# A change to a kernel

A Trainium2 kernel in Tile for eight cores. Each change is traced through the code before it is run; then its result is given, and at the end why.

## The inputs

From the reference program:

~~~python
D_MODEL = 1024
BATCH = 1
SEQ = 1024
DEPTH = 1
HEAD_DIM = 64
BLOCK = 128
RMS_EPS = 1e-6
SUBLN_EPS = 1e-5
A_HEADS = 4
A_QK = A_HEADS * 2 * HEAD_DIM
A_WIDTH = A_HEADS * 2 * HEAD_DIM
B_HEADS = 8
B_KV_HEADS = 2
B_GROUP = B_HEADS // B_KV_HEADS
B_WIDTH = B_HEADS * HEAD_DIM
B_KV = B_KV_HEADS * HEAD_DIM
WINDOW = 128
C_HEADS = 8
C_WIDTH = C_HEADS * HEAD_DIM
N_BRANCH = 3
SPLITS = (A_QK, A_QK, A_WIDTH, A_WIDTH,
          B_WIDTH, B_KV, B_KV, B_WIDTH,
          C_WIDTH, C_WIDTH, C_WIDTH, C_HEADS, C_WIDTH,
          N_BRANCH * D_MODEL)
D_IN = sum(SPLITS)
kernel_name = "hybrid_diff_swa_fox_gated_block"
_drawn_inputs = setup_float32
def setup_float32(seed: int = 0) -> dict:
    key = jax.random.key(0)
    ks = jax.random.split(key, 16)
    f32 = jnp.float32
    nrm = lambda k, shape: jax.random.normal(k, shape, dtype=f32)
    return {
        "x": nrm(ks[0], (BATCH, SEQ, D_MODEL)),
        "norm_gain": 1.0 + 0.05 * nrm(ks[1], (DEPTH, D_MODEL)),
        "w_in": nrm(ks[2], (DEPTH, D_MODEL, D_IN)) * D_MODEL ** -0.5,
        "b_forget": 0.1 * nrm(ks[3], (DEPTH, C_HEADS)),
        "lambda_q1": 0.1 * nrm(ks[4], (DEPTH, HEAD_DIM)),
        "lambda_k1": 0.1 * nrm(ks[5], (DEPTH, HEAD_DIM)),
        "lambda_q2": 0.1 * nrm(ks[6], (DEPTH, HEAD_DIM)),
        "lambda_k2": 0.1 * nrm(ks[7], (DEPTH, HEAD_DIM)),
        "subln_gain": 1.0 + 0.05 * nrm(ks[8], (DEPTH, 2 * HEAD_DIM)),
        "sinks": 0.5 * nrm(ks[9], (DEPTH, B_HEADS)),
        "w_up_a": nrm(ks[10], (DEPTH, A_WIDTH, D_MODEL)) * A_WIDTH ** -0.5,
        "w_up_b": nrm(ks[11], (DEPTH, B_WIDTH, D_MODEL)) * B_WIDTH ** -0.5,
        "w_up_c": nrm(ks[12], (DEPTH, C_WIDTH, D_MODEL)) * C_WIDTH ** -0.5,
        "w_o": nrm(ks[13], (DEPTH, D_MODEL, D_MODEL)) * D_MODEL ** -0.5,
        "final_gain": 1.0 + 0.05 * nrm(ks[14], (D_MODEL,)),
    }
def setup_float32(seed=0):
    import zlib
    import numpy as np
    out = dict(_drawn_inputs(seed))
    spreads = {}
    factors = {'b_forget': 5.764,
     'lambda_k1': 7.219,
     'lambda_q2': 7.594,
     'lambda_k2': 2.919,
     'subln_gain': 4.479,
     'sinks': 8.0}
    for name, (base, spread) in spreads.items():
        noise = np.random.default_rng([zlib.crc32(name.encode()), seed]).standard_normal(out[name].shape)
        drawn = base * np.exp(spread * noise) if base else spread * noise
        out[name] = __import__('jax').numpy.asarray(drawn.astype(out[name].dtype))
    for name, factor in factors.items():
        out[name] = (out[name] * factor).astype(out[name].dtype)
    return out
def setup_inputs():
    return {k: jnp.asarray(v).astype(jnp.bfloat16) for k, v in setup_float32(0).items()}
~~~

## The kernel

This version passes the check below.

~~~python
import numpy as np
import ml_dtypes
import concourse.bass as bass
import concourse.tile as tile
from concourse import libnrt, mybir
BF = mybir.dt.bfloat16
F32 = mybir.dt.float32
ALU = mybir.AluOpType
ACT = mybir.ActivationFunctionType
AX = mybir.AxisListType
GROUPS = [list(range(8))]
NEG = -1.0e30
O_QA, O_KA, O_VA, O_GA = 0, 512, 1024, 1536
O_QB, O_KB, O_VB, O_GB = 2048, 2560, 2688, 2816
O_QC, O_KC, O_VC, O_FC, O_GC, O_GM = 3328, 3840, 4352, 4864, 4872, 5384
def input_shard_spec():
    return {"x": (None, ("core_a", "core_b", "hbm"), None)}
def _tables():
    p = np.arange(128)[:, None]
    f = np.arange(128)[None, :]
    rel = np.arange(1024)[None, :] - 896.0
    rel = np.where(rel > p, NEG, rel)
    big = rel.astype(np.float32)
    masks = np.concatenate([np.where(f > p, NEG, 0.0), p <= f], axis=1)
    j = np.arange(256)[None, :]
    dist = p - j + 128
    tb = np.where((dist >= 0) & (dist < 128), -dist, NEG)
    tb0 = tb.copy()
    tb0[:, :128] = NEG
    tabb = np.stack([tb0] + [tb] * 7)
    slope = np.array([[2.0 ** (-2.0 * (r // 2 + 1))] for r in range(8)], np.float32)
    bf = ml_dtypes.bfloat16
    return big, masks.astype(bf), tabb.astype(bf), slope, np.eye(128).astype(bf)
def kernel(tc, ins, outs):
    nc = tc.nc
    big_np, masks_np, tabb_np, slope_np, ident_np = _tables()
    big_d = nc.inline_tensor(big_np, name="c_big")
    masks_d = nc.inline_tensor(masks_np, name="c_masks")
    tabb_d = nc.inline_tensor(tabb_np, name="c_tabb")
    slope_d = nc.inline_tensor(slope_np, name="c_slope")
    ident_d = nc.inline_tensor(ident_np, name="c_ident")
    out = outs[0]
    w_in = ins["w_in"][0].rearrange("(c p) n -> p c n", p=128)
    pid_s = nc.sync.partition_id()
    with (
        tc.sbuf_pool(name="const", bufs=1) as cp,
        tc.sbuf_pool(name="work", bufs=2) as wp,
        tc.psum_pool(name="ps", bufs=1) as pp,
        nc.allow_non_contiguous_dma(reason="column slices"),
        nc.allow_low_precision(reason="bf16 operands"),
    ):
        V, S, G, T = nc.vector, nc.scalar, nc.gpsimd, nc.tensor
        def ct(shape, dt, name, tag=None):
            return cp.tile(shape, dt, name=name, tag=tag or name)
        def after(ins, *others, sync=True):
            cls = mybir.DependencyClass.Sync if sync else mybir.DependencyClass.NoSync
            for o in others:
                tc.add_manual_dep(ins.ins, o.ins.name, mybir.DependencyInfo(cls, mybir.DependencyReason.DATA))
            return ins
        def chain(prev, ins):
            if prev is not None:
                after(ins, prev, sync=False)
            return ins
        x_sb = ct([128, 1024], BF, "x_sb")
        nc.sync.dma_start(out=x_sb[:], in_=ins["x"][0])
        gain = ct([128, 1024], BF, "gain")
        nc.sync.dma_start(out=gain[:], in_=ins["norm_gain"][0].partition_broadcast(128))
        ident = ct([128, 128], BF, "ident")
        nc.gpsimd.dma_start(out=ident[:], in_=ident_d[:, :])
        wv = ct([128, 8, 129], BF, "wv")
        for k, off in enumerate((O_VA, O_VC)):
            nc.sync.dma_start(out=wv[:, :, k * 64:(k + 1) * 64], in_=w_in[:, :, bass.ds(pid_s * 64 + off, 64)])
        nc.sync.dma_start(out=wv[:, :, 128:129], in_=w_in[:, :, bass.ds(pid_s + O_FC, 1)])
        bfor = ct([128, 1], BF, "bfor")
        nc.sync.dma_start(out=bfor[:], in_=ins["b_forget"][0:1, bass.ds(pid_s, 1)].partition_broadcast(128))
        wqk = ct([128, 8, 256], BF, "wqk")
        nc.sync.dma_start(out=wqk[:, :, 0:64], in_=w_in[:, :, bass.ds(pid_s * 64 + O_KA, 64)])
        warm = ct([128, 512], BF, "warm")
        V.memset(warm[:], 0.0)
        ones = ct([128, 128], F32, "ones")
        G.memset(ones[:], 1.0)
        vs = ct([128, 3, 8, 64], BF, "vs")
        mhalf = ct([128, 4], F32, "mhalf")
        G.memset(mhalf[:], -0.5)
        def warmup(count):
            for _ in range(count):
                psw = pp.tile([128, 512], F32, name="sa", tag="sa", bufs=2)
                T.matmul(psw[:], lhsT=warm[:, 0:128], rhs=warm[:], start=True, stop=True)
        warmup(8)
        junk = wp.tile([128, 1024], BF, name="junk", tag="junk", bufs=1)
        ss = ct([128, 2], F32, "ss")
        S.activation(junk[:, 0:512], x_sb[:, 0:512], ACT.Square, accum_out=ss[:, 0:1])
        V.tensor_tensor_reduce(junk[:, 512:1024], x_sb[:, 512:1024], x_sb[:, 512:1024], 1.0, 1024e-6, ALU.mult, ALU.add, ss[:, 1:2])
        ms = ct([128, 1], F32, "ms")
        msl = V.tensor_tensor(ms[:], ss[:, 0:1], ss[:, 1:2], ALU.add)
        xg = wp.tile([128, 1024], BF, name="xg", tag="jk2")
        after(V.tensor_tensor(xg[:], x_sb[:], gain[:], ALU.mult), msl, sync=False)
        rstd = ct([128, 1], F32, "rstd")
        G.tensor_tensor(rstd[:], ms[:], mhalf[:, 0:1], ALU.pow)
        xn = wp.tile([128, 1024], BF, name="xn", tag="jk2")
        for k in range(2):
            V.tensor_scalar(xn[:, k * 512:k * 512 + 512], xg[:, k * 512:k * 512 + 512], rstd[:], 32.0, ALU.mult, ALU.mult)
        ht = ct([128, 8, 128], BF, "ht")
        htf = ht[:].rearrange("p c s -> p (c s)")
        for k, nm in enumerate(("pst", "po", "mm", "mm")):
            pst = pp.tile([128, 256], BF, name=nm, tag=nm, bufs=2 if nm == "mm" else 1)
            for c in range(2):
                T.transpose(pst[:, c * 128:(c + 1) * 128], xn[:, (k * 2 + c) * 128:(k * 2 + c + 1) * 128], ident[:])
            (S.copy if k % 2 else V.tensor_copy)(htf[:, k * 256:k * 256 + 256], pst[:])
        warmup(8)
        hta_t = ct([128, 4, 8, 2, 128], BF, "hta", tag="hta")
        hta = [hta_t[:, k] for k in range(4)]
        hold = ct([128, 1], F32, "hold")
        with tc.collective(replica_groups=GROUPS, shared_outs=[h[:] for h in hta], sems=4) as cc:
            incs = []
            for k in range(4):
                incs.append(cc.remote_dma_broadcast_einops(
                    hta[k][:].rearrange("p r c s -> p r (c s)"), htf[:, k * 256:(k + 1) * 256],
                    remote_sem=cc.sems[k], repeat="R p f -> S p R f"))
            held = tc.keep_in_program_order(G.memset(hold[:], 0.0))
            for k in range(4):
                cc.wait_inc(cc.sems[k], incs[k], acquire=[hta[k][:]])
        def load(dst, src):
            return after(nc.sync.dma_start(out=dst, in_=src), held)
        def hx(sb, c):
            return hta[c // 2][:, sb, c % 2, :]
        for k, off in ((1, O_KC), (2, O_QA), (3, O_QC)):
            load(wqk[:, :, k * 64:(k + 1) * 64], w_in[:, :, bass.ds(pid_s * 64 + off, 64)])
        slope = ct([128, 1], F32, "slope")
        load(slope[:], slope_d[bass.ds(pid_s, 1), :].partition_broadcast(128))
        rel = ct([128, 1024], F32, "rel")
        load(rel[:], big_d[:, :])
        masks = ct([128, 256], BF, "masks")
        load(masks[:], masks_d[:, :])
        maskq, triub = masks[:, 0:128], masks[:, 128:256]
        tabb = ct([128, 256], BF, "tabb")
        load(tabb[:], tabb_d[bass.ds(pid_s, 1), :, :].rearrange("o p n -> (o p) n"))
        sink = ct([128, 8], BF, "sink")
        load(sink[:], ins["sinks"][0].partition_broadcast(128))
        htp = ct([128, 4, 256], BF, "htp")
        for k in range(4):
            nc.sync.dma_start(out=htp[:, k, :], in_=hta[k][:].rearrange("p r c s -> p r (c s)")[:, bass.ds((pid_s + 7) % 8, 1), :].rearrange("p o f -> p (o f)"))
        wkvb = ct([128, 8, 256], BF, "wkvb")
        load(wkvb[:], w_in[:, :, O_KB:O_KB + 256])
        wqb = ct([128, 8, 512], BF, "wqb")
        load(wqb[:], w_in[:, :, O_QB:O_QB + 512])
        wg = ct([128, 8, 576], BF, "wg")
        for k, off in enumerate((O_GA, O_GB, O_GC)):
            load(wg[:, :, 384 + k * 64:448 + k * 64], w_in[:, :, bass.ds(pid_s * 64 + off, 64)])
        for b in (2, 1, 0):
            load(wg[:, :, b * 128:(b + 1) * 128], w_in[:, :, bass.ds(pid_s * 128 + O_GM + b * 1024, 128)])
        wup = {}
        for nm in ("b", "c", "a"):
            wup[nm] = ct([128, 4, 1024], BF, "wup_" + nm)
            load(wup[nm][:], ins["w_up_" + nm][0].rearrange("(c p) n -> p c n", p=128))
        wo = ct([128, 8, 1024], BF, "wo")
        for half in range(2):
            load(wo[:, half * 4:half * 4 + 4, :], ins["w_o"][0].rearrange("(c p) n -> p c n", p=128)[:, half * 4:half * 4 + 4, :])
        lam4 = ct([128, 4, 64], BF, "lam4")
        for k, nm in enumerate(("lambda_q1", "lambda_k1", "lambda_q2", "lambda_k2")):
            load(lam4[:, k, :], ins[nm][0].partition_broadcast(128))
        subg = ct([128, 128], BF, "subg")
        load(subg[:], ins["subln_gain"][0].partition_broadcast(128))
        fgain = ct([128, 1024], BF, "fgain", tag="gain")
        load(fgain[:], ins["final_gain"][:].partition_broadcast(128))
        def mm_tile():
            return pp.tile([128, 512], F32, name="mm", tag="mm", bufs=2)
        fz = ct([128, 8], F32, "fz")
        def sc_tile(nm):
            return pp.tile([128, 512], F32, name=nm, tag=nm, bufs=2)
        psv = [sc_tile(nm)[:].rearrange("p (b n) -> p b n", b=2) for nm in ("sa", "sa", "sc", "sc")]
        for kh in range(4):
            for sb in range(8):
                for c in range(2):
                    T.matmul(psv[sb // 2][:, sb % 2, 0:129], lhsT=hta[kh][:, sb, c, :], rhs=wv[:, kh * 2 + c, :],
                             start=kh == 0 and c == 0 and sb % 2 == 0, stop=kh == 3 and c == 1 and sb % 2 == 1)
        for g in range(4):
            V.tensor_scalar(fz[:, g * 2:g * 2 + 2], psv[g][:, :, 128], bfor[:], None, ALU.add)
            S.copy(vs[:, 0:2, g * 2:g * 2 + 2, :].rearrange("p s b d -> p b s d"),
                   psv[g][:, :, 0:128].rearrange("p b (s d) -> p b s d", s=2))
        with tc.collective(replica_groups=GROUPS, shared_outs=[vs[:, 2]], sems=1, stream="pair") as cc:
            for arm in tc.SwitchCoreId([mybir.EngineType.Pool]):
                peer = libnrt.logical_to_physical_core_id(arm.logical ^ 1, arm.node_id_4)
                sib = libnrt.CoreAddress.from_physical(peer)
                mask = libnrt.get_dma_mask_from_physical(arm.pa.phys, peer)
                cc.remote_dma(vs[:, 2], vs[:, 0], remote_sem=cc.sems[0], pid=sib.pnc, routing_id=sib.rid, dma_engine_mask=mask)
            cc.wait_inc(cc.sems[0], mask.bit_count(), acquire=[vs[:, 2]])
        qT = ct([128, 1024], BF, "qT")
        kT = ct([128, 1024], BF, "kT")
        kts = []
        def qk(half):
            for w, dst in ((0, kT), (128, qT)):
                ps = mm_tile()
                for c in range(8):
                    T.matmul(ps[:].rearrange("p (a b) -> p a b", a=4), lhsT=wqk[:, c, w:w + 128],
                             rhs=hta[c // 2][:, half * 4:half * 4 + 4, c % 2, :], start=c == 0, stop=c == 7)
                if w:
                    S.mul(dst[:, half * 512:half * 512 + 512], ps[:], 0.125)
                else:
                    kts.append(V.tensor_copy(dst[:, half * 512:half * 512 + 512], ps[:]))
        accm = ct([128, 2, 8], F32, "accm")
        rsum = ct([128, 2, 8], F32, "rsum")
        snd = ct([128, 8, 192], BF, "snd")
        mxl = []
        probs = {}
        def scores(i):
            n = (i + 1) * 128
            sr = [wp.tile([128, 1024], F32, name="sr", tag="sr", bufs=3) for _ in range(2)]
            for lo in range(0, n, 512):
                hi = min(n, lo + 512)
                w, last = hi - lo, hi == n
                psa, psc = sc_tile("sa"), sc_tile("sc")
                prev = None
                for ps, r in ((psc, 64), (psa, 0)):
                    prev = chain(prev, T.matmul(ps[:, 0:w], lhsT=qT[r:r + 64, i * 128:(i + 1) * 128], rhs=kT[r:r + 64, lo:hi], start=True, stop=not (last and r)))
                if last:
                    chain(prev, T.matmul(psc[:, w - 128:w], lhsT=ident[:], rhs=maskq, start=False, stop=True))
                for h, ps, bias in ((0, psa, biasa[:, 1024 - n + lo:1024 - n + hi]), (1, psc, cneg[:, lo:hi])):
                    acc = accm[:, h, i:i + 1]
                    mxl.append(V.tensor_tensor_reduce(sr[h][:, lo:hi], ps[:, 0:w], bias, -1.0, acc if lo else 3.0e38, ALU.add, ALU.min, acc))
            for h in range(2):
                pr = wp.tile([128, 1024], BF, name="pr", tag="pr", bufs=3)
                S.activation(pr[:, 0:n], sr[h][:, 0:n], ACT.Exp, bias=accm[:, h, i:i + 1], scale=-1.0, accum_out=rsum[:, h, i:i + 1])
                probs[i, h] = pr
        def attend(i):
            n = (i + 1) * 128
            po = pp.tile([128, 3, 64], F32, name="po", tag="po")
            for h, slots in ((0, ((0, 0), (1, 2))), (1, ((2, 1),))):
                pst = pp.tile([128, 1024], BF, name="pst", tag="pst")
                for j in range(i + 1):
                    T.transpose(pst[:, j * 128:(j + 1) * 128], probs[i, h][:, j * 128:(j + 1) * 128], ident[:])
                pt = wp.tile([128, 1024], BF, name="pt", tag="pt", bufs=3)
                V.tensor_copy(pt[:, 0:n], pst[:, 0:n])
                for k, slot in slots:
                    for j in range(i + 1):
                        T.matmul(po[:, k, :], lhsT=pt[:, j * 128:(j + 1) * 128], rhs=vs[:, slot, j, :], start=j == 0, stop=j == i)
            rc = wp.tile([128, 2], F32, name="rc", tag="rc")
            V.reciprocal(rc[:], rsum[:, :, i])
            V.tensor_scalar(snd[:, i, 0:128].rearrange("p (s d) -> p s d", s=2), po[:, 0:2, :], rc[:, 0:1], None, ALU.mult)
            V.tensor_scalar(snd[:, i, 128:192], po[:, 2, :], rc[:, 1:2], None, ALU.mult)
        gs1 = ct([128, 8, 192], BF, "gs1")
        gs2 = ct([128, 8, 384], BF, "gs2")
        def gab(k):
            ps = pp.tile([128, 2, 192], F32, name="mm", tag="mm", bufs=2)
            for sb in range(2):
                for c in range(8):
                    T.matmul(ps[:, sb, :], lhsT=hx(k * 2 + sb, c), rhs=wg[:, c, 384:576], start=c == 0, stop=c == 7)
            tg = wp.tile([128, 2, 192], BF, name="tg", tag="tg")
            S.activation(tg[:], ps[:], ACT.Tanh, scale=0.5)
            V.scalar_tensor_tensor(gs1[:, k * 2:k * 2 + 2, :], tg[:], 1.0, ps[:], ALU.add, ALU.mult)
        def gm(b, half):
            ps = mm_tile()
            for c in range(8):
                T.matmul(ps[:].rearrange("p (a b) -> p a b", a=4), lhsT=wg[:, c, b * 128:(b + 1) * 128],
                         rhs=hta[c // 2][:, half * 4:half * 4 + 4, c % 2, :], start=c == 0, stop=c == 7)
            S.activation(gs2[:, half * 4:half * 4 + 4, b * 128:(b + 1) * 128],
                         ps[:].rearrange("p (a b) -> p a b", a=4), ACT.Tanh, scale=0.5)
        def proj_bq():
            ps = mm_tile()
            for t in range(4):
                for c in range(8):
                    T.matmul(ps[:, t * 128:(t + 1) * 128], lhsT=wqb[:, c, t * 128:(t + 1) * 128], rhs=ht[:, c, :], start=c == 0, stop=c == 7)
            S.mul(qbT[:].rearrange("p t s -> p (t s)"), ps[:], 0.125)
        def proj_bkv():
            ps = mm_tile()
            for blk, src in ((0, htp[:].rearrange("p k (c s) -> p (k c) s", c=2)), (1, ht[:])):
                for c in range(8):
                    T.matmul(ps[:, blk * 128:(blk + 1) * 128], lhsT=wkvb[:, c, 0:128], rhs=src[:, c, :], start=c == 0, stop=c == 7)
                for c in range(8):
                    T.matmul(ps[:, 256 + blk * 128:256 + (blk + 1) * 128], lhsT=src[:, c, :], rhs=wkvb[:, c, 128:256], start=c == 0, stop=c == 7)
            for kv in range(2):
                for dup in range(2):
                    S.copy(kbT[dup * 64:dup * 64 + 64, kv, :], ps[kv * 64:kv * 64 + 64, 0:256])
            S.copy(vb[:].rearrange("p b k -> p (b k)"), ps[:, 256:512])
        def attend_b(yb_ps, hh):
            pst = pp.tile([128, 1024], BF, name="pst", tag="pst")
            for k in range(8):
                h, blk = hh * 4 + k // 2, k % 2
                T.transpose(pst[:, k * 128:(k + 1) * 128], pb[:, h, blk * 128:(blk + 1) * 128], ident[:])
            ptb = wp.tile([128, 1024], BF, name="pt", tag="pt", bufs=3)
            S.copy(ptb[:], pst[:])
            for k in range(8):
                h, blk = hh * 4 + k // 2, k % 2
                T.matmul(yb_ps[:, h * 64:(h + 1) * 64], lhsT=ptb[:, k * 128:(k + 1) * 128],
                         rhs=vb[:, blk, hh * 64:(hh + 1) * 64], start=blk == 0, stop=blk == 1)
        qbT = ct([128, 4, 128], BF, "qbT")
        kbT = ct([128, 2, 256], BF, "kbT")
        vb = ct([128, 2, 128], BF, "vb")
        qk(0)
        nab = ct([128, 8], F32, "nab")
        V.scalar_tensor_tensor(nab[:], fz[:], -1.0, fz[:], ALU.mult, ALU.min)
        ea = ct([128, 8], F32, "ea")
        S.activation(ea[:], nab[:], ACT.Exp)
        la = ct([128, 8], F32, "la")
        S.activation(la[:], ea[:], ACT.Ln, bias=1.0)
        nlogf = ct([128, 8], F32, "nlogf")
        mz = ct([128, 8], F32, "mz")
        V.tensor_scalar(mz[:], fz[:], 0.0, None, ALU.min)
        after(V.tensor_tensor(nlogf[:], la[:], mz[:], ALU.subtract), kts[0], sync=False)
        lhi = ct([128, 8], BF, "lhi")
        V.tensor_copy(lhi[:], nlogf[:])
        llo = ct([128, 8], BF, "llo")
        V.tensor_tensor(llo[:], nlogf[:], lhi[:], ALU.subtract)
        incl = ct([128, 8], F32, "incl")
        V.tensor_tensor_scan(incl[:], ones[:, 0:8], nlogf[:], 0.0, ALU.mult, ALU.add)
        excl = ct([128, 8], F32, "excl")
        V.tensor_tensor(excl[:], incl[:], nlogf[:], ALU.subtract)
        pse = pp.tile([128, 8], F32, name="po", tag="po")
        T.matmul(pse[:], lhsT=ones[:], rhs=excl[:], start=True, stop=True)
        offc = ct([128, 8], F32, "offc")
        V.tensor_copy(offc[:], pse[:])
        cneg = ct([128, 1024], F32, "cneg")
        for half in range(2):
            ps = sc_tile("sa")
            for b in range(4):
                blk = half * 4 + b
                for k, part in enumerate((lhi, llo)):
                    T.matmul(ps[:, b * 128:(b + 1) * 128], lhsT=part[:, blk:blk + 1].to_broadcast([128, 128]),
                             rhs=triub, start=k == 0, stop=k == 1)
            V.tensor_tensor(cneg[:, half * 512:half * 512 + 512].rearrange("p (b k) -> p b k", b=4),
                            ps[:].rearrange("p (b k) -> p b k", b=4),
                            offc[:, half * 4:half * 4 + 4].unsqueeze(2).to_broadcast([128, 4, 128]), ALU.add)
        biasa = rel
        G.tensor_scalar(rel[:], rel[:], slope[:], None, ALU.mult)
        x4 = ct([128, 1024], BF, "x4")
        after(G.tensor_scalar(x4[:], x_sb[:], 4.0, None, ALU.mult), held, sync=False)
        for i in range(4):
            scores(i)
        qk(1)
        for i in range(4):
            attend(i)
        nsink = ct([128, 8], F32, "nsink")
        G.tensor_scalar(nsink[:], sink[:], -1.0, None, ALU.mult)
        negb = ct([128, 8], F32, "negb")
        rsb = ct([128, 8], F32, "rsb")
        pb = ct([128, 8, 256], BF, "pb")
        biasb = ct([128, 8, 256], BF, "biasb")
        for h in range(8):
            G.tensor_scalar(biasb[:, h, :], tabb[:], 2.0 ** (-(h + 1)), None, ALU.mult)
        def scores_b(t2):
            pl = sc_tile("sa")
            ph = sc_tile("sc")
            for k in range(2):
                t = t2 * 2 + k
                T.matmul(pl[:, k * 256:(k + 1) * 256], lhsT=qbT[0:64, t, :], rhs=kbT[0:64, t2, :], start=True, stop=True)
                T.matmul(ph[:, k * 256:(k + 1) * 256], lhsT=qbT[64:128, t, :], rhs=kbT[64:128, t2, :], start=True, stop=True)
            for k in range(2):
                for base, src in ((0, pl), (1, ph)):
                    h = (t2 * 2 + k) * 2 + base
                    tb = wp.tile([128, 256], F32, name="tb", tag="tb", bufs=2)
                    V.tensor_tensor_reduce(tb[:], src[:, k * 256:(k + 1) * 256], biasb[:, h, :], -1.0, nsink[:, h:h + 1],
                                           ALU.add, ALU.min, negb[:, h:h + 1])
                    S.activation(pb[:, h, :], tb[:], ACT.Exp, bias=negb[:, h:h + 1], scale=-1.0, accum_out=rsb[:, h:h + 1])
        scores(7)
        proj_bq()
        scores(6)
        proj_bkv()
        attend(7)
        gab(0)
        scores_b(0)
        gab(1)
        scores(5)
        attend(6)
        gab(2)
        scores_b(1)
        gab(3)
        scores(4)
        attend(5)
        gm(2, 0)
        attend(4)
        gm(2, 1)
        esk = ct([128, 8], F32, "esk")
        V.tensor_tensor(esk[:], sink[:], negb[:], ALU.add)
        S.activation(esk[:], esk[:], ACT.Exp)
        rb = ct([128, 8], F32, "rb")
        V.tensor_tensor(rb[:], rsb[:], esk[:], ALU.add)
        V.reciprocal(rb[:], rb[:])
        yb_ps = pp.tile([128, 512], F32, name="yb_ps", tag="po")
        attend_b(yb_ps, 0)
        gm(1, 0)
        attend_b(yb_ps, 1)
        ybn = ct([128, 8, 64], BF, "ybn")
        V.tensor_tensor(ybn[:], yb_ps[:].rearrange("p (h d) -> p h d", h=8),
                        rb[:].unsqueeze(2).to_broadcast([128, 8, 64]), ALU.mult)
        gm(1, 1)
        for half in range(2):
            gm(0, half)
        lj = ct([128, 64], F32, "lj")
        ld = ct([128, 2], F32, "ld")
        after(V.tensor_tensor_reduce(lj[:], lam4[:, 0, :], lam4[:, 1, :], 1.0, 0.0, ALU.mult, ALU.add, ld[:, 0:1]), mxl[-1], sync=False)
        V.tensor_tensor_reduce(lj[:], lam4[:, 2, :], lam4[:, 3, :], 1.0, 0.0, ALU.mult, ALU.add, ld[:, 1:2])
        le = ct([128, 2], F32, "le")
        S.activation(le[:], ld[:], ACT.Exp)
        nlam = ct([128, 1], F32, "nlam")
        V.tensor_tensor(nlam[:], le[:, 1:2], le[:, 0:1], ALU.subtract)
        V.tensor_scalar(nlam[:], nlam[:], -0.2, None, ALU.add)
        after(V.tensor_scalar(fgain[:], fgain[:], 8.0, None, ALU.mult), mxl[-1], sync=False)
        sub8 = ct([128, 128], F32, "sub8")
        after(V.tensor_scalar(sub8[:], subg[:], 0.8 * 128.0 ** 0.5, None, ALU.mult), mxl[-1], sync=False)
        def exchange(dst, src):
            with tc.collective(replica_groups=GROUPS, shared_outs=[dst[:]], sems=1) as cc:
                inc = cc.remote_dma_broadcast_einops(dst[:], src[:], remote_sem=cc.sems[0], rearrange="R p S f -> S p R f")
                cc.wait_inc(cc.sems[0], inc, acquire=[dst[:]])
        gr1 = ct([128, 8, 192], BF, "gr1")
        gr2 = ct([128, 8, 384], BF, "gr2")
        rcv = ct([128, 8, 192], BF, "rcv")
        exchange(gr1, gs1)
        exchange(rcv, snd)
        yb = ct([128, 512], BF, "yb")
        V.tensor_tensor(yb[:].rearrange("p (h d) -> p h d", h=8), ybn[:], gr1[:, :, 64:128], ALU.mult)
        sgA = ct([128, 4, 128], BF, "sgA")
        V.tensor_tensor(sgA[:].rearrange("p h (m f) -> p h m f", m=2),
                        gr1[:, :, 0:64].rearrange("p (h m) f -> p h m f", m=2),
                        sub8[:].rearrange("p (m f) -> p m f", m=2).unsqueeze(1).to_broadcast([128, 4, 2, 64]), ALU.mult)
        comb = ct([128, 4, 128], BF, "comb")
        rv = rcv[:, :, 0:128].rearrange("p (h m) f -> p h m f", m=2)
        for k in range(2):
            V.scalar_tensor_tensor(comb[:, :, k * 64:k * 64 + 64], rv[:, :, 1, 64 - k * 64:128 - k * 64], nlam[:],
                                   rv[:, :, 0, k * 64:k * 64 + 64], ALU.mult, ALU.add)
        sq = ct([128, 4, 128], BF, "sq")
        ms4 = ct([128, 4], F32, "ms4")
        for h in range(4):
            V.tensor_tensor_reduce(sq[:, h, :], comb[:, h, :], comb[:, h, :], 1.0, 128e-5, ALU.mult, ALU.add, ms4[:, h:h + 1])
        rs4 = ct([128, 4], F32, "rs4")
        G.tensor_tensor(rs4[:], ms4[:], mhalf[:], ALU.pow)
        exchange(gr2, gs2)
        def flip(nm, y, tag):
            pst = pp.tile([128, 512], BF, name=tag, tag=tag, bufs=2 if tag in ("sa", "sc") else 1)
            for c in range(4):
                T.transpose(pst[:, c * 128:(c + 1) * 128], y[:, c * 128:(c + 1) * 128], ident[:])
            yT = ct([128, 512], BF, "yT" + nm)
            S.copy(yT[:], pst[:])
            return yT
        def up(nm, yT, halves, half):
            for dc in range(4):
                d = (half * 4 + dc) * 128
                for c in range(4):
                    T.matmul(halves[half][:, dc * 128:(dc + 1) * 128], lhsT=wup[nm][:, c, d:d + 128],
                             rhs=yT[:, c * 128:(c + 1) * 128], start=c == 0, stop=c == 3)
        def gate(dst, u, half, b):
            hs = slice(half * 4, half * 4 + 4)
            V.scalar_tensor_tensor(dst[:, hs, :], gr2[:, hs, b * 128:(b + 1) * 128], 1.0,
                                   u[half].rearrange("p (a b) -> p a b", a=4), ALU.add, ALU.mult)
        yc = ct([128, 512], BF, "yc")
        V.tensor_tensor(yc[:].rearrange("p (h d) -> p h d", h=8), rcv[:, :, 128:192], gr1[:, :, 128:192], ALU.mult)
        ya = ct([128, 512], BF, "ya")
        for h in range(4):
            V.scalar_tensor_tensor(ya[:, h * 128:(h + 1) * 128], comb[:, h, :], rs4[:, h:h + 1], sgA[:, h, :], ALU.mult, ALU.mult)
        yTb = flip("b", yb, "po")
        yTc = flip("c", yc, "pst")
        yTa = flip("a", ya, "sc")
        ub = [mm_tile()[:] for _ in range(2)]
        uc = [sc_tile("sa")[:] for _ in range(2)]
        ua = [sc_tile("sc")[:] for _ in range(2)]
        mrg = {nm: ct([128, 8, 128], BF, "mrg" + nm) for nm in "abc"}
        mT = ct([128, 8, 128], BF, "mT", tag="kT")
        for half in range(2):
            up("b", yTb, ub, half)
            gate(mrg["b"], ub, half, 1)
        for half in range(2):
            hs = slice(half * 4, half * 4 + 4)
            up("c", yTc, uc, half)
            gate(mrg["c"], uc, half, 2)
            V.tensor_tensor(mrg["b"][:, hs, :], mrg["b"][:, hs, :], mrg["c"][:, hs, :], ALU.add)
            up("a", yTa, ua, half)
            gate(mrg["a"], ua, half, 0)
            V.tensor_tensor(mT[:, hs, :], mrg["a"][:, hs, :], mrg["b"][:, hs, :], ALU.add)
        og = wp.tile([128, 1024], F32, name="og", tag="ogt", bufs=1)
        oss = ct([128, 2], F32, "oss")
        pso = [mm_tile() for _ in range(2)]
        for half in range(2):
            T.matmul(pso[half][:], lhsT=ident[:], rhs=x4[:, half * 512:(half + 1) * 512], start=True, stop=False)
        for ch in range(2):
            for half in range(2):
                for c in range(ch * 4, ch * 4 + 4):
                    T.matmul(pso[half][:], lhsT=mT[:, c, :], rhs=wo[:, c, half * 512:(half + 1) * 512],
                             start=False, stop=c == 7)
        for half in range(2):
            hs = slice(half * 512, half * 512 + 512)
            S.activation(junk[:, hs], pso[half][:], ACT.Square, scale=0.25, accum_out=oss[:, half:half + 1])
            if half:
                oms = ct([128, 1], F32, "oms")
                omsl = V.scalar_tensor_tensor(oms[:], oss[:, 0:1], 1024e-6, oss[:, 1:2], ALU.add, ALU.add)
            ogl = V.tensor_tensor(og[:, hs], pso[half][:], fgain[:, hs], ALU.mult)
        after(ogl, omsl, sync=False)
        orstd = ct([128, 1], F32, "orstd")
        G.tensor_tensor(orstd[:], oms[:], mhalf[:, 0:1], ALU.pow)
        fin = ct([128, 1024], BF, "fin", tag="qT")
        for k in range(4):
            q = slice(k * 256, (k + 1) * 256)
            if k % 2:
                S.mul(fin[:, q], og[:, q], orstd[:])
            else:
                V.tensor_scalar(fin[:, q], og[:, q], orstd[:], None, ALU.mult)
        every = ct([128, 4, 8, 256], BF, "every", tag="hta")
        parts = ((0, 64, 0), (64, 128, 0), (0, 128, 1), (0, 128, 2), (0, 128, 3))
        with tc.collective(replica_groups=GROUPS, shared_outs=[every[:]], sems=len(parts)) as cc:
            for arm in tc.SwitchCoreId([mybir.EngineType.Pool]):
                rank = arm.logical % 8
                base = arm.logical - rank
                routes = []
                for r in range(8):
                    phys = libnrt.logical_to_physical_core_id(base + r, arm.node_id_4)
                    routes.append((phys, libnrt.CoreAddress.from_physical(phys)))
                p0, root = routes[0]
                for sem, (lo, hi, k) in zip(cc.sems, parts):
                    cc.remote_dma(every[lo:hi, k, rank, :], fin[lo:hi, k * 256:(k + 1) * 256], remote_sem=sem, pid=root.pnc,
                                  routing_id=root.rid, dma_engine_mask=libnrt.get_dma_mask_from_physical(routes[rank][0], p0))
                if rank == 0:
                    total = sum(libnrt.get_dma_mask_from_physical(p, p0).bit_count() for p, _ in routes)
                    for sem, (lo, hi, k) in zip(cc.sems, parts):
                        cc.wait_inc(sem, total, acquire=[every[lo:hi, k]])
        with tc.If(pid_s == 0):
            for lo, hi, k in parts:
                nc.sync.dma_start(out=out[0].rearrange("(r p) f -> p r f", p=128)[lo:hi, :, k * 256:(k + 1) * 256], in_=every[lo:hi, k])
~~~

## The check

Each version is built for the chip and then run in the instruction-level simulator with its race detector on. The run must end, and the outputs must be finite and agree with the reference within bounds. A version can fail by a data race, a semaphore race, a deadlock, NaN or inf, wrong values, a read of memory that it has not written, or a refusal by the build. The simulator fills memory that was never written with NaN and refuses most reads of bytes that still belong to an earlier tile. Tile gives a tile its slot at its first write; tiles of one tag take their slots in the order in which the code first writes them, while other ready work may be reordered; a deadlock over slots is found when the kernel is built.

## Change 1, to the kernel above

~~~diff
--- before.py
+++ after.py
@@ -82,32 +82,33 @@
         vs = ct([128, 3, 8, 64], BF, "vs")
         mhalf = ct([128, 4], F32, "mhalf")
         G.memset(mhalf[:], -0.5)
-        def warmup(count):
+        def warmup(count, prev=None):
             for _ in range(count):
                 psw = pp.tile([128, 512], F32, name="sa", tag="sa", bufs=2)
-                T.matmul(psw[:], lhsT=warm[:, 0:128], rhs=warm[:], start=True, stop=True)
-        warmup(8)
+                prev = chain(prev, T.matmul(psw[:], lhsT=warm[:, 0:128], rhs=warm[:], start=True, stop=True))
+            return prev
+        warmed = warmup(8)
         junk = wp.tile([128, 1024], BF, name="junk", tag="junk", bufs=1)
         ss = ct([128, 2], F32, "ss")
         S.activation(junk[:, 0:512], x_sb[:, 0:512], ACT.Square, accum_out=ss[:, 0:1])
-        V.tensor_tensor_reduce(junk[:, 512:1024], x_sb[:, 512:1024], x_sb[:, 512:1024], 1.0, 1024e-6, ALU.mult, ALU.add, ss[:, 1:2])
-        ms = ct([128, 1], F32, "ms")
-        msl = V.tensor_tensor(ms[:], ss[:, 0:1], ss[:, 1:2], ALU.add)
-        xg = wp.tile([128, 1024], BF, name="xg", tag="jk2")
-        after(V.tensor_tensor(xg[:], x_sb[:], gain[:], ALU.mult), msl, sync=False)
+        V.tensor_tensor_reduce(junk[:, 512:1024], x_sb[:, 512:1024], x_sb[:, 512:1024], 1.0 / 1024.0, 1e-6, ALU.mult, ALU.add, ss[:, 1:2])
         rstd = ct([128, 1], F32, "rstd")
-        G.tensor_tensor(rstd[:], ms[:], mhalf[:, 0:1], ALU.pow)
-        xn = wp.tile([128, 1024], BF, name="xn", tag="jk2")
-        for k in range(2):
-            V.tensor_scalar(xn[:, k * 512:k * 512 + 512], xg[:, k * 512:k * 512 + 512], rstd[:], 32.0, ALU.mult, ALU.mult)
+        S.activation(rstd[:], ss[:, 0:1], ACT.Sqrt, bias=ss[:, 1:2], scale=1.0 / 1024.0)
+        V.reciprocal(rstd[:], rstd[:])
+        xn = wp.tile([128, 1024], BF, name="xn", tag="jk2", bufs=1)
+        for k in range(4):
+            q = slice(k * 256, k * 256 + 256)
+            V.scalar_tensor_tensor(xn[:, q], x_sb[:, q], rstd[:], gain[:, q], ALU.mult, ALU.mult)
         ht = ct([128, 8, 128], BF, "ht")
         htf = ht[:].rearrange("p c s -> p (c s)")
         for k, nm in enumerate(("pst", "po", "mm", "mm")):
             pst = pp.tile([128, 256], BF, name=nm, tag=nm, bufs=2 if nm == "mm" else 1)
             for c in range(2):
-                T.transpose(pst[:, c * 128:(c + 1) * 128], xn[:, (k * 2 + c) * 128:(k * 2 + c + 1) * 128], ident[:])
-            (S.copy if k % 2 else V.tensor_copy)(htf[:, k * 256:k * 256 + 256], pst[:])
-        warmup(8)
+                warmed = chain(warmed, T.transpose(pst[:, c * 128:(c + 1) * 128], xn[:, (k * 2 + c) * 128:(k * 2 + c + 1) * 128], ident[:]))
+            evac = (S.copy if k % 2 else V.tensor_copy)(htf[:, k * 256:k * 256 + 256], pst[:])
+        warmup(8, warmed)
+        pre = ct([128, 1], F32, "pre")
+        after(S.activation(pre[:], warm[:, 0:1], ACT.Exp), evac, sync=False)
         hta_t = ct([128, 4, 8, 2, 128], BF, "hta", tag="hta")
         hta = [hta_t[:, k] for k in range(4)]
         hold = ct([128, 1], F32, "hold")
@@ -137,9 +138,6 @@
         load(tabb[:], tabb_d[bass.ds(pid_s, 1), :, :].rearrange("o p n -> (o p) n"))
         sink = ct([128, 8], BF, "sink")
         load(sink[:], ins["sinks"][0].partition_broadcast(128))
-        htp = ct([128, 4, 256], BF, "htp")
-        for k in range(4):
-            nc.sync.dma_start(out=htp[:, k, :], in_=hta[k][:].rearrange("p r c s -> p r (c s)")[:, bass.ds((pid_s + 7) % 8, 1), :].rearrange("p o f -> p (o f)"))
         wkvb = ct([128, 8, 256], BF, "wkvb")
         load(wkvb[:], w_in[:, :, O_KB:O_KB + 256])
         wqb = ct([128, 8, 512], BF, "wqb")
@@ -260,18 +258,26 @@
             for t in range(4):
                 for c in range(8):
                     T.matmul(ps[:, t * 128:(t + 1) * 128], lhsT=wqb[:, c, t * 128:(t + 1) * 128], rhs=ht[:, c, :], start=c == 0, stop=c == 7)
-            S.mul(qbT[:].rearrange("p t s -> p (t s)"), ps[:], 0.125)
+            qv = qbT[:].rearrange("p (e o) s -> p e o s", o=2)
+            for g in range(2):
+                for o in range(2):
+                    S.mul(qv[g * 64:g * 64 + 64, :, o, :],
+                          ps[o * 64:o * 64 + 64, g * 256:g * 256 + 256].rearrange("p (e s) -> p e s", e=2), 0.125)
         def proj_bkv():
-            ps = mm_tile()
-            for blk, src in ((0, htp[:].rearrange("p k (c s) -> p (k c) s", c=2)), (1, ht[:])):
-                for c in range(8):
-                    T.matmul(ps[:, blk * 128:(blk + 1) * 128], lhsT=wkvb[:, c, 0:128], rhs=src[:, c, :], start=c == 0, stop=c == 7)
-                for c in range(8):
-                    T.matmul(ps[:, 256 + blk * 128:256 + (blk + 1) * 128], lhsT=src[:, c, :], rhs=wkvb[:, c, 128:256], start=c == 0, stop=c == 7)
-            for kv in range(2):
-                for dup in range(2):
-                    S.copy(kbT[dup * 64:dup * 64 + 64, kv, :], ps[kv * 64:kv * 64 + 64, 0:256])
-            S.copy(vb[:].rearrange("p b k -> p (b k)"), ps[:, 256:512])
+            ps = pp.tile([128, 2, 128], F32, name="mm", tag="mm", bufs=2)
+            for c in range(8):
+                T.matmul(ps[:, 0, :], lhsT=wkvb[:, c, 0:128], rhs=ht[:, c, :], start=c == 0, stop=c == 7)
+            for c in range(8):
+                T.matmul(ps[:, 1, :], lhsT=ht[:, c, :], rhs=wkvb[:, c, 128:256], start=c == 0, stop=c == 7)
+            S.copy(kvb[:, 1], ps[:].rearrange("p t k -> p (t k)"))
+            with tc.collective(replica_groups=GROUPS, shared_outs=[kvb[:, 0]], sems=1, stream="next") as cc:
+                for arm in tc.SwitchCoreId([mybir.EngineType.Pool]):
+                    rank = arm.logical % 8
+                    peer = libnrt.logical_to_physical_core_id(arm.logical - rank + (rank + 1) % 8, arm.node_id_4)
+                    nxt = libnrt.CoreAddress.from_physical(peer)
+                    mask = libnrt.get_dma_mask_from_physical(arm.pa.phys, peer)
+                    cc.remote_dma(kvb[:, 0], kvb[:, 1], remote_sem=cc.sems[0], pid=nxt.pnc, routing_id=nxt.rid, dma_engine_mask=mask)
+                cc.wait_inc(cc.sems[0], mask.bit_count(), acquire=[kvb[:, 0]])
         def attend_b(yb_ps, hh):
             pst = pp.tile([128, 1024], BF, name="pst", tag="pst")
             for k in range(8):
@@ -282,10 +288,9 @@
             for k in range(8):
                 h, blk = hh * 4 + k // 2, k % 2
                 T.matmul(yb_ps[:, h * 64:(h + 1) * 64], lhsT=ptb[:, k * 128:(k + 1) * 128],
-                         rhs=vb[:, blk, hh * 64:(hh + 1) * 64], start=blk == 0, stop=blk == 1)
+                         rhs=kvb[:, blk, 128 + hh * 64:192 + hh * 64], start=blk == 0, stop=blk == 1)
         qbT = ct([128, 4, 128], BF, "qbT")
-        kbT = ct([128, 2, 256], BF, "kbT")
-        vb = ct([128, 2, 128], BF, "vb")
+        kvb = ct([128, 2, 256], BF, "kvb")
         qk(0)
         nab = ct([128, 8], F32, "nab")
         V.scalar_tensor_tensor(nab[:], fz[:], -1.0, fz[:], ALU.mult, ALU.min)
@@ -342,19 +347,19 @@
             ph = sc_tile("sc")
             for k in range(2):
                 t = t2 * 2 + k
-                T.matmul(pl[:, k * 256:(k + 1) * 256], lhsT=qbT[0:64, t, :], rhs=kbT[0:64, t2, :], start=True, stop=True)
-                T.matmul(ph[:, k * 256:(k + 1) * 256], lhsT=qbT[64:128, t, :], rhs=kbT[64:128, t2, :], start=True, stop=True)
+                T.matmul(pl[:, k * 256:(k + 1) * 256], lhsT=qbT[0:64, t, :], rhs=kvb[0:64, :, 0:128], start=True, stop=True)
+                T.matmul(ph[:, k * 256:(k + 1) * 256], lhsT=qbT[64:128, t, :], rhs=kvb[64:128, :, 0:128], start=True, stop=True)
             for k in range(2):
                 for base, src in ((0, pl), (1, ph)):
-                    h = (t2 * 2 + k) * 2 + base
+                    h = t2 * 2 + k + 4 * base
                     tb = wp.tile([128, 256], F32, name="tb", tag="tb", bufs=2)
                     V.tensor_tensor_reduce(tb[:], src[:, k * 256:(k + 1) * 256], biasb[:, h, :], -1.0, nsink[:, h:h + 1],
                                            ALU.add, ALU.min, negb[:, h:h + 1])
                     S.activation(pb[:, h, :], tb[:], ACT.Exp, bias=negb[:, h:h + 1], scale=-1.0, accum_out=rsb[:, h:h + 1])
         scores(7)
+        proj_bkv()
+        scores(6)
         proj_bq()
-        scores(6)
-        proj_bkv()
         attend(7)
         gab(0)
         scores_b(0)
@@ -394,7 +399,7 @@
         nlam = ct([128, 1], F32, "nlam")
         V.tensor_tensor(nlam[:], le[:, 1:2], le[:, 0:1], ALU.subtract)
         V.tensor_scalar(nlam[:], nlam[:], -0.2, None, ALU.add)
-        after(V.tensor_scalar(fgain[:], fgain[:], 8.0, None, ALU.mult), mxl[-1], sync=False)
+        after(V.tensor_scalar(fgain[:], fgain[:], 0.25, None, ALU.mult), mxl[-1], sync=False)
         sub8 = ct([128, 128], F32, "sub8")
         after(V.tensor_scalar(sub8[:], subg[:], 0.8 * 128.0 ** 0.5, None, ALU.mult), mxl[-1], sync=False)
         def exchange(dst, src):
@@ -424,12 +429,13 @@
         rs4 = ct([128, 4], F32, "rs4")
         G.tensor_tensor(rs4[:], ms4[:], mhalf[:], ALU.pow)
         exchange(gr2, gs2)
+        flipped = []
         def flip(nm, y, tag):
             pst = pp.tile([128, 512], BF, name=tag, tag=tag, bufs=2 if tag in ("sa", "sc") else 1)
             for c in range(4):
                 T.transpose(pst[:, c * 128:(c + 1) * 128], y[:, c * 128:(c + 1) * 128], ident[:])
             yT = ct([128, 512], BF, "yT" + nm)
-            S.copy(yT[:], pst[:])
+            flipped.append(S.copy(yT[:], pst[:]))
             return yT
         def up(nm, yT, halves, half):
             for dc in range(4):
@@ -449,6 +455,7 @@
         yTb = flip("b", yb, "po")
         yTc = flip("c", yc, "pst")
         yTa = flip("a", ya, "sc")
+        after(S.activation(pre[:], ones[:, 0:1], ACT.Sqrt), flipped[-1], sync=False)
         ub = [mm_tile()[:] for _ in range(2)]
         uc = [sc_tile("sa")[:] for _ in range(2)]
         ua = [sc_tile("sc")[:] for _ in range(2)]
@@ -462,6 +469,8 @@
             up("c", yTc, uc, half)
             gate(mrg["c"], uc, half, 2)
             V.tensor_tensor(mrg["b"][:, hs, :], mrg["b"][:, hs, :], mrg["c"][:, hs, :], ALU.add)
+        for half in range(2):
+            hs = slice(half * 4, half * 4 + 4)
             up("a", yTa, ua, half)
             gate(mrg["a"], ua, half, 0)
             V.tensor_tensor(mT[:, hs, :], mrg["a"][:, hs, :], mrg["b"][:, hs, :], ALU.add)
@@ -479,12 +488,13 @@
             hs = slice(half * 512, half * 512 + 512)
             S.activation(junk[:, hs], pso[half][:], ACT.Square, scale=0.25, accum_out=oss[:, half:half + 1])
             if half:
+                orstd = ct([128, 1], F32, "orstd")
+                S.activation(orstd[:], oss[:, 1:2], ACT.Sqrt, bias=oms[:], scale=1.0 / 1024.0)
+            ogl = V.tensor_tensor(og[:, hs], pso[half][:], fgain[:, hs], ALU.mult)
+            if not half:
                 oms = ct([128, 1], F32, "oms")
-                omsl = V.scalar_tensor_tensor(oms[:], oss[:, 0:1], 1024e-6, oss[:, 1:2], ALU.add, ALU.add)
-            ogl = V.tensor_tensor(og[:, hs], pso[half][:], fgain[:, hs], ALU.mult)
-        after(ogl, omsl, sync=False)
-        orstd = ct([128, 1], F32, "orstd")
-        G.tensor_tensor(orstd[:], oms[:], mhalf[:, 0:1], ALU.pow)
+                V.tensor_scalar(oms[:], oss[:, 0:1], 1.0 / 1024.0, 1e-6, ALU.mult, ALU.add)
+        V.reciprocal(orstd[:], orstd[:])
         fin = ct([128, 1024], BF, "fin", tag="qT")
         for k in range(4):
             q = slice(k * 256, (k + 1) * 256)
~~~

### Trace

1. The hunks in order.
- `warmup` takes and returns `prev`; PE order chain over `sa` tiles and the transposes.
- Norm: `ms`, `xg` and the Pool `pow` go; ScalarE Sqrt, VectorE reciprocal, `xn` in four quarters, `jk2` with one buffer.
- `pre` is new, written by an Exp.
- `htp` and its four DMAs go.
- `proj_bq` permutes `qbT`; `proj_bkv` projects only the own block and sends `kvb[:, 1]` to the next core's `kvb[:, 0]`.
- `attend_b` and `scores_b` read `kvb`; head index changes; projection order swaps.
- `fgain` factor 0.25; `flipped`; Sqrt into `pre`; merge loop split; final norm by Sqrt and reciprocal.

2. Can the PE chain close a cycle with slots? The links run eight warmups, eight transposes, eight warmups, matching code order. `sa` has two buffers and its warmup tiles have no reader, so the third takes the slot after the first matmul. The transposes use `pst`, `po` and two `mm` slots; the chain waits only for earlier PE work. With sa 2, sc 2, mm 2, po 1 and pst 1, eight banks remain in use. No cycle arises.

3. Does the first norm keep its value? `tensor_tensor_reduce` elsewhere takes (ps + bias) times -1 with min, so scale acts on the op0 result and the next argument seeds the reduction. Now `ss[:, 1:2]` = sum of the second half / 1024 + 1e-6. Sqrt computes sqrt(ss0/1024 + ss1): mean square plus eps, strictly positive. The reciprocal then gives rstd in F32. `xn[:, q]` = x * rstd * gain; k=0 covers 0:256 and k=3 covers 768:1024. The former 32 cancelled the unscaled sum, so values agree. `rstd` written by ScalarE and read by VectorE is a tracked dependency.

4. Who writes `pre` and its input? `warm` is memset to zero before; Exp yields 1. The NoSync edge is to `evac`, whose last value is k=3, `S.copy`, the same engine. The later Sqrt reads `ones`, memset earlier, with its edge to the third flip's `S.copy`, also ScalarE. Neither result feeds an output.

5. Is `htp` still read? Its only reader was the old `proj_bkv`, now replaced. The removed DMAs were readers of `hta`; the remaining readers still hold their acquire waits. The space falls: `htp` 2048 bytes, `kbT` 1024, `vb` 512 and one `jk2` slot of 2048 leave; `kvb` adds 1024.

6. Do the query heads match the keys? In `ps`, tile t, half o holds head 2t+o. For g=0, e=0, o=1: `ps[64:128, 0:256]`, e=0 is t=0, head 1, landing in `qbT[0:64, 1]`. For g=1, e=1, o=1: t=3, head 7, landing in `qbT[64:128, 3]`. So `qbT[g*64.., idx]` is head 4g+idx. Both [64, 2, 128] views agree. In `scores_b`, t2=0, k=0 gives t=0: heads 0 and 4, as `t2 * 2 + k + 4 * base` says; t2=1, k=1 gives 3 and 7. All eight `negb`, `rsb` and `pb` columns are written once. Rows 0:64 of K are kv head 0, rows 64:128 kv head 1, matching groups of four.

7. Are K and V laid out as read? `ps[:, 0, :]` has kv dims on partitions and positions free; `ps[:, 1, :]` has positions on partitions and V dims free. Both groups share one bank, but the first ends at its c=7 before the second starts; the Trainium skill's PSUM page says `first_mm` clears bits and not data, so the finished K half survives. The copy is [128, 256] to [128, 256]. `attend_b` reads columns 128+hh*64 to 192+hh*64: 128:192 and 192:256. Block 0 is the previous core's block and block 1 the own one, as `tabb` orders its 256 columns.

8. Does the matmul into `pl` fit? Output is [128, 256] in two dims, rhs `kvb[0:64, :, 0:128]` is [64, 2, 128]: 256 columns each, streamed block then position, so columns 0:128 are block 0. Other 3-D rhs uses reshape the output to match; whether the builder demands equal rank rather than equal count is not printed. The order of elements is right and the access steps along the partition, so no hardware rule is broken.

9. Is the neighbour transfer ordered? Core r sends `kvb[:, 1]` after its `S.copy`; the destination is core (r+1)%8, so core 0 receives from core 7. Each `kvb[:, 0]` has one writer, is never written locally, and its tag has no earlier tile, so no earlier reader can be overtaken. `acquire=[kvb[:, 0]]` puts score and V matmuls behind the wait. Core 0's received block is masked by `tb0`, and it is finite data.

10. Is the wait count right on every core? `mask.bit_count()` is read after the arm loop, so the last arm's value applies to all cores, while core r receives the count of the r-1 to r mask. The pair exchange uses the same form over symmetric neighbours; the final gather sums per route. Unequal counts across ring hops would overwait or underwait. The function body is left out, and the printed lines do not show unequal counts; this stays the least certain place.

11. Can the moved calls deadlock? `proj_bkv` now precedes `scores(6)`; its `mm` tile is read by one `S.copy` and released. `proj_bq` takes the other. The transfer reads only `kvb[:, 1]`, which needs `wkvb` and `ht`, and no core needs a received block before sending, so the ring has no circular wait. `nsink` and `biasb` are Pool work written earlier in the code.

12. Is the final norm defined before use? Trip half=0: Square into `oss[:, 0:1]`, `ogl`, then `oms` = oss0/1024 + 1e-6. Trip half=1: Square into `oss[:, 1:2]`, then Sqrt of oss1/1024 + oms. The accumulator `pso` carries a factor 4; Square's scale 0.25 removes it, and `fgain` * 0.25 removes it from `og`. Formerly 8/32 = 0.25: equal. The reciprocal precedes all four `fin` quarters by data dependency.

13. Does the split merge change results or slots? `mrg["b"]` for both halves is complete before the `a` loop adds it. The flip of `a` in `sc` is read by its copy before `ua` cycles both slots; `uc` lives in `sa`; `pso` follows `ub` in `mm`. Code order still matches slot order.

14. The forecast weighs two open matters, the rank of the `pl` operand and equal hop counts, against values and layouts that all agree. The riskiest new access is the remote write into `kvb[:, 0]`, closed by `cc.wait_inc(cc.sems[0], mask.bit_count(), acquire=[kvb[:, 0]])` provided hop counts are equal. A pass is expected.

Verdict before the run: it passes the check (chance of passing: 70 in 100).

### Result

The version failed with a semaphore race.

~~~text
concourse.bass_interp.WorkerRaceCondition: Worker process crashed during simulation: 2 (exit code 1), 4 (exit code 1), 8 (exit code 1)
Worker 2 raised bass_rust.SemaphoreRace: PE (I-5803) waits for semaphore $106 collective_5_88 >= 8, which can be met part-way through core 0 (I-1139) (incremented it to 16): on hardware the wait may pass before all of it has landed.
(The other workers' errors are in this exception's `raised`, and on stderr.)
~~~

## Trying a fix

Step 10 found it: PE I-5803 on worker 2 waits for 8 on semaphore $106, the last arm's `mask.bit_count()`, while core 0's I-1139 raises it to 16. Each arm must announce the count of its incoming hop. The `pair` exchange, already passing with its form, stays.

~~~diff
--- before.py
+++ after.py
@@ -278,5 +278,6 @@
                     mask = libnrt.get_dma_mask_from_physical(arm.pa.phys, peer)
                     cc.remote_dma(kvb[:, 0], kvb[:, 1], remote_sem=cc.sems[0], pid=nxt.pnc, routing_id=nxt.rid, dma_engine_mask=mask)
-                cc.wait_inc(cc.sems[0], mask.bit_count(), acquire=[kvb[:, 0]])
+                    prior = libnrt.logical_to_physical_core_id(arm.logical - rank + (rank + 7) % 8, arm.node_id_4)
+                    cc.wait_inc(cc.sems[0], libnrt.get_dma_mask_from_physical(prior, arm.pa.phys).bit_count(), acquire=[kvb[:, 0]])
         def attend_b(yb_ps, hh):
             pst = pp.tile([128, 1024], BF, name="pst", tag="pst")
~~~

Each arm now announces the bit count of the mask its predecessor uses, source first as in the final gather. The join pads smaller totals to the largest, so matmuls after it wait for the full transfer on every core. Each arm sends ahead of its `cc.wait_inc` and needs no received block to send, so the ring cannot lock, and no space is added. The remaining risk is a second fault in the norms or head order, which the trace found consistent. Chance of passing: 86 in 100.

The patched version passed the check.

The run confirms that a count announced in each arm, from the sender's mask, satisfies the check; the patched version was not run on a chip. It cures the fault, because each core's readers now wait for its whole incoming hop. The ring transfer and every other part of the change stay, and nothing is given up. The `pair` exchange still reads its count after the loop, which rests on all its hops having equal counts.

## Why change 1 failed

The deciding rule is that a wait for at least a count proves a transfer complete only when the count covers all that the transfer adds. It comes from the message and from the Trainium skill's DMA page. Before the change no ring transfer existed: each core read the previous block out of its own gathered `hta`, behind that buffer's waits.

On a chip this would do harm: the message says the wait may pass before all has landed, and the Trainium skill's DMA page says an intermediate count does not tell which bytes have landed.

The trace in hindsight. Step 10 reached the right line and let it go: it closed with "the printed lines do not show unequal counts" and passed the version on that.

The code hinted otherwise. The final gather computes `sum(libnrt.get_dma_mask_from_physical(p, p0).bit_count() for p, _ in routes)`, adding route by route, a form that allows for routes that differ. The pair exchange, which step 10 called the same form, covers only `arm.logical ^ 1` hops, whereas the ring mixes those with hops between pairs. That the exchange passed with one count for all its hops says nothing about hops of another kind.

Step 9 is right that `acquire=[kvb[:, 0]]` puts the matmuls behind the wait, but it took this as ordering them after the transfer: `acquire` holds readers only up to the announced count, which did not put all of them behind the whole transfer. Step 14 repeated the condition as "provided hop counts are equal" and still forecast a pass. Step 8's worry about operand rank was closed by the patched version, which built and passed.

To carry over. When the hops of a remote transfer can differ in their masks, as round a ring, work out each receiver's count from its own sender's mask. A count read after a per-core loop is the last arm's, and serves every core only where all the hops have that count.
